# A change to a kernel

A Trainium2 kernel in raw Bass. Each change is traced through the code before it is run; then its result is given, and at the end why.

## The inputs

From the reference program:

~~~python
D_MODEL = 1024
BATCH = 1
SEQ = 256
DEPTH = 1
DEC_BATCH = 8
DEC_SEQ = 8
PAST_LEN = 2048
PAGE_SIZE = 128
HGRN_HEADS = 4
HGRN_DK = 128
HGRN_DV = 128
GLA_HEADS = 4
GLA_DK = 64
GLA_DV = 128
GLA_GATE_RANK = 16
GLA_GATE_NORMALIZER = 16.0
CHUNK = 16
N_EXPERTS = 32
TOP_K = 4
D_FF = D_MODEL
SWIGLU_LIMIT = 7.0
SWIGLU_ALPHA = 1.702
EPS = 1e-6
HK = HGRN_HEADS * HGRN_DK
HV = HGRN_HEADS * HGRN_DV
GK = GLA_HEADS * GLA_DK
GV = GLA_HEADS * GLA_DV
SPLITS = (HK, HK, HV, HV, GK, GK, GV, GLA_GATE_RANK, GV, D_MODEL, D_MODEL)
P_TOTAL = HK + HK + HV + HV + GK + GK + GV + GLA_GATE_RANK + GV + D_MODEL + D_MODEL
kernel_name = "hgrn2_gla_gated_merge_moe_adaln_step"
_drawn_inputs = setup_inputs
def setup_inputs(seed: int = 0) -> dict:
    key = jax.random.key(seed)
    ks = jax.random.split(key, 32)
    def nrm(k, shape, s):
        return jax.random.normal(k, shape, jnp.float32) * s
    D = D_MODEL
    return {
        "x_prompt": nrm(ks[0], (BATCH, SEQ, D), 1.0),
        "x_sample": nrm(ks[1], (DEC_BATCH, DEC_SEQ, D), 1.0),
        "c_prompt": nrm(ks[2], (BATCH, D), 1.0),
        "c_sample": nrm(ks[3], (DEC_BATCH, D), 1.0),
        "state_hgrn": nrm(ks[4], (DEPTH, DEC_BATCH, HGRN_HEADS, HGRN_DK, HGRN_DV), 0.1),
        "state_gla": nrm(ks[5], (DEPTH, DEC_BATCH, GLA_HEADS, GLA_DK, GLA_DV), 0.1),
        "ada_w": nrm(ks[6], (DEPTH, D, 6 * D), 0.5 * D ** -0.5),
        "ada_b": nrm(ks[7], (DEPTH, 6 * D), 0.01),
        "norm1_g": 1.0 + nrm(ks[8], (DEPTH, D), 0.02),
        "norm2_g": 1.0 + nrm(ks[9], (DEPTH, D), 0.02),
        "w_in": nrm(ks[10], (DEPTH, D, P_TOTAL), D ** -0.5),
        "hgrn_lb": 1.0 + nrm(ks[11], (DEPTH + 1, HK), 0.1),
        "hgrn_norm_g": 1.0 + nrm(ks[12], (DEPTH, HGRN_DV), 0.02),
        "gla_gate_w2": nrm(ks[13], (DEPTH, GLA_GATE_RANK, GK), GLA_GATE_RANK ** -0.5),
        "gla_gate_b": nrm(ks[14], (DEPTH, GK), 0.01),
        "gla_norm_g": 1.0 + nrm(ks[15], (DEPTH, GLA_DV), 0.02),
        "w_branch_h": nrm(ks[16], (DEPTH, HV, D), HV ** -0.5),
        "w_branch_g": nrm(ks[17], (DEPTH, GV, D), GV ** -0.5),
        "w_out": nrm(ks[18], (DEPTH, D, D), D ** -0.5),
        "router_w": nrm(ks[19], (DEPTH, D, N_EXPERTS), D ** -0.5),
        "router_b": nrm(ks[20], (DEPTH, N_EXPERTS), 0.01),
        "exp_w_gu": nrm(ks[21], (DEPTH, N_EXPERTS, D, 2 * D_FF), D ** -0.5),
        "exp_b_gu": nrm(ks[22], (DEPTH, N_EXPERTS, 2 * D_FF), 0.01),
        "exp_w_dn": nrm(ks[23], (DEPTH, N_EXPERTS, D_FF, D), D_FF ** -0.5),
        "exp_b_dn": nrm(ks[24], (DEPTH, N_EXPERTS, D), 0.01),
        "final_g": 1.0 + nrm(ks[25], (D,), 0.02),
    }
def setup_inputs(seed=0):
    import zlib
    import numpy as np
    out = dict(_drawn_inputs(seed))
    spreads = {}
    factors = {'norm2_g': 3.266,
     'hgrn_norm_g': 8.0,
     'gla_gate_b': 8.0,
     'gla_norm_g': 8.0,
     'router_b': 5.639,
     'exp_b_gu': 8.0,
     'exp_b_dn': 61.337,
     'final_g': 7.611}
    for name, (base, spread) in spreads.items():
        noise = np.random.default_rng([zlib.crc32(name.encode()), seed]).standard_normal(out[name].shape)
        drawn = base * np.exp(spread * noise) if base else spread * noise
        out[name] = __import__('jax').numpy.asarray(drawn.astype(out[name].dtype))
    for name, factor in factors.items():
        out[name] = (out[name] * factor).astype(out[name].dtype)
    return out
~~~

## The kernel

This version passes the check below. Parts that the changes do not touch are left out, as marked.

~~~python
from contextlib import ExitStack
import numpy as np
import concourse.bass as bass
from concourse import mybir
F32 = mybir.dt.float32
BF16 = mybir.dt.bfloat16
I32 = mybir.dt.int32
ACT = mybir.ActivationFunctionType
ALU = mybir.AluOpType
AX = mybir.AxisListType.X
ds = bass.ds
P = 128
D = 1024
DC = D // P
TP, NSEQ, TSQ = 256, 8, 8
T = TP + NSEQ * TSQ
TILES = [(0, 128), (128, 128), (256, 64)]
NROW = 1 + NSEQ
H = 4
RANK = 16
E = 32
TOPK = 4
CAP = 32
CH = 32
NCH = TP // CH
MAXEXTRA = TOPK * T // CAP
NI = E + MAXEXTRA + 1
NTHR = -(-T // CAP)
EPS = 1e-6
ROOT_SCALE = 1.0 / 32.0
LIMIT, ALPHA = 7.0, 1.702
GATE_NORM = 16.0
CLAMP = 40.0
NSLOT, SLOT = 12, 2048
NAHEAD = 8
GRP = P // CAP
HALF = D // GRP
LATE0 = 4808
ARENA = 21200
QT = T // 4
REC_BANKS = (0, 1, 2, 3, 4)
CONST_COLS = {}
def _constants():
    cols = []
    def put(name, a):
        b = np.zeros((P, a.shape[1]), np.float32)
        b[:a.shape[0]] = a
        CONST_COLS[name] = (sum(c.shape[1] for c in cols), a.shape[1])
        cols.append(b)
    i = np.arange(P)
    put("ident", np.eye(P))
    put("before", (i[:, None] < i[None, :]).astype(np.float32))
    put("mask_prompt", ((i[:, None] <= i[None, :]) & (i[:, None] // CH == i[None, :] // CH)).astype(np.float32))
    j = np.arange(NSEQ * TSQ)
    put("mask_sample", ((j[:, None] <= j[None, :]) & (j[:, None] // TSQ == j[None, :] // TSQ)).astype(np.float32))
    t = np.arange(T)
    first = np.where(t < TP, t % CH == 0, t % TSQ == 0)
    put("carry", np.tile(np.where(first, 0.0, 1.0), (P, 1)))
    put("seq", (j[:, None] // TSQ % 4 == np.arange(4)[None, :]).astype(np.float32))
    put("chunk", (i[:, None] // CH % 2 == np.arange(2)[None, :]).astype(np.float32))
    put("slot_no", np.tile(np.arange(P) % CAP, (P, 1)))
    put("item_no", np.tile(np.arange(NI), (P, 1)))
    e = np.arange(E)
    put("thr", np.tile(np.concatenate([[-1.0], CAP * np.arange(1, NTHR)]), (P, 1)))
# ... lines 65 to 67 left out
    put("rank_at", np.tile(rank_at, (E, 1)))
# ... lines 69 to 72 left out
    put("head_col", np.tile((np.arange(96 + P) == 96).astype(np.float32), (P, 1)))
    return np.concatenate(cols, 1)
CONSTS = _constants()
NCONST = CONSTS.shape[1]
VEC = {"ada_b": (0, 48), "norm1": (48, 8), "norm2": (56, 8), "final": (64, 8), "lb": (72, 8),
       "hgain": (80, 1), "ggain": (81, 1), "gla_b": (82, 2)}
NVEC = 84
GROUPS = [
# ... lines 81 to 88 left out
FILL = {(0, "a"): ["gq0"], (0, "b"): ["gq1"], (0, "c0"): ["gk0"],
# ... lines 90 to 94 left out
TOK = [f"tok{p}{q}" for q in range(2) for p in range(3)]
def _turns():
    def owned(names):
        return [(n, "s" if n[:2] in ("hi", "gv", "hf", "ma", "mb", "to", "ss") or n in ("logits", "lsh") or n[:-1] == "ada" else "v") for n in names]
    def blocks(g):
        return [b[0] for b in GROUPS[g][2]]
    first = ["ss1", "ada0", "adaT0"] + blocks(0) + ["ada1"] + blocks(1) + ["adaT1", "ada2", "adaT2"]
    out = [(n, o, (6 - (len(first) - 1 - i)) % 7) for i, (n, o) in enumerate(owned(first))]
    out += [(n, o, 5 + i % 2) for i, (n, o) in enumerate(owned(sum((FILL[k] for k in FILL if k[0] < 4), [])))]
    out += [(n, o, bank) for (n, o), bank in zip(owned(blocks(4)[:6]), (5, 6, 0, 1, 2, 3))]
# ... lines 105 to 115 left out
TURNS = _turns()
TURN = {name: n for n, (name, _, _) in enumerate(TURNS)}
def taken_count(n):
    return sum(1 for _, o, _ in TURNS[:n + 1] if o == TURNS[n][1])
def slot_plan():
    plan, used = [], 0
    last = [g[2][-1][0] for g in GROUPS]
# ... lines 123 to 133 left out
NPRE = len(PLAN)
GROUP_SLOT = [8, 20, 32, 36, 40, 44]
IT_SLOTS = 12
NLEAD = 3
SLOT0 = NPRE % NSLOT
def build(nc, a):
    ctx = ExitStack()
    with ctx:
        def sb(name, shape, dt=F32):
            return ctx.enter_context(nc.sbuf_tensor(name, shape, dt))
        def sem(name):
            return ctx.enter_context(nc.semaphore(name))
# ... lines 146 to 153 left out
        ones = sb("ones", [P, P])
        itemtab = sb("itemtab", [1, 2 * E + 1], I32)
        lbt = sb("lbt", [P, 3, H])
        big = arena[:, 0:6 * H * T]
        spot = [6 * H * T]
        def early(n):
            spot[0] += n
            assert spot[0] <= ARENA
            return arena[:, spot[0] - n:spot[0]]
# ... lines 163 to 176 left out
        def late(s):
            return arena[:, LATE0 + s * SLOT:LATE0 + (s + 1) * SLOT]
# ... lines 179 to 186 left out
        def cut(at, n):
            return bigv[:, at:at + n]
        HT = H * T
        def units(ap, n):
            return ap.rearrange("p (u t) -> p u t", u=n)
# ... lines 192 to 202 left out
        def C(name, rows=P):
            at, n = CONST_COLS[name]
            return consts[0:rows, at:at + n]
        def V(name):
            at, n = VEC[name]
            return vec[:, at:at + n]
        off = [0]
        def take(n):
            off[0] += n
            assert off[0] <= LATE0
            return arena[:, off[0] - n:off[0]]
        Sel = take(3 * CAP).rearrange("p (a j) -> p a j", a=3)
        SelW = take(3 * P).rearrange("p (a j) -> p a j", a=3)
        SelWT = take(T)
        gtok, h2g = take(HALF), take(HALF)
        gbuf, ubuf, sbuf_, actb = (take(HALF) for _ in range(4))
        OHI, ohi_from = take(NI), take(NI)
        assert off[0] <= 2 * HT
        off[0] = 2 * HT
        bgu = take(1024).bitcast(BF16)
        bdn = take(HALF)
        actT, dng = take(HALF), take(HALF)
        posI = take(3 * NI).rearrange("p (a i) -> p a i", a=3)
        wI = take(3 * NI).rearrange("p (a i) -> p a i", a=3)
        bsel = take(CAP // 2).bitcast(BF16)
        yacc = gates
# ... lines 229 to 231 left out
        def rtake(n, k=3):
            roff[0] += n * k
            assert roff[0] <= 6 * T
            return rt[:, roff[0] - n * k:roff[0]].rearrange("p (a e) -> p a e", a=k)
# ... lines 236 to 248 left out
        startrep = rtake(P, 1)
        frow = rtake(NI, 1)
        lower = ctx.enter_context(nc.psum_tensor("bank0", [P, 4, 512], F32))
        upper = ctx.enter_context(nc.psum_tensor("bank4", [P, 4, 512], F32))
        banks = [lower[:, g, :] for g in range(4)] + [upper[:, g, :] for g in range(4)]
# ... lines 254 to 289 left out
        selw_ready, selw_flipped, selw_copied = sem("selw_ready"), sem("selw_flipped"), sem("selw_copied")
        act_flipped, act_copied, dn_ready, dn_copied = sem("act_flipped"), sem("act_copied"), sem("dn_ready"), sem("dn_copied")
        scattered, summed = sem("scattered"), sem("summed")
        x3sq_ready, ss3_ready, scale3_ready, root3_ready, y_ready = (sem("x3sq_ready"), sem("ss3_ready"), sem("scale3_ready"),
# ... lines 294 to 297 left out
            def __init__(self, eng, sem_):
                self.eng, self.sem, self.n, self.base = eng, sem_, 0, 0
            def then_wait(self, ins):
                ins.then_inc(self.sem, 1)
                self.n += 1
                self.eng.wait_ge(self.sem, self.base + self.n)
        def wait_taken(eng, n):
            owner = TURNS[n][1]
            eng.wait_ge(taken[owner], taken_count(n))
        def bank_of(name):
            return banks[TURNS[TURN[name]][2]]
        def wait_filled(eng, name):
            eng.wait_ge(turn_filled, TURN[name] + 1)
        def landed(eng, n):
            eng.wait_ge(slot_landed[n % NSLOT], 16 * (n // NSLOT + 1))
        def item_slot(s):
            return (SLOT0 + s) % NSLOT
        def item_landed_count(s):
            return 16 * ((NPRE + s) // NSLOT + 1)
        def item_buffer(s, odd):
            return late(s) if odd and s < NAHEAD else ring[:, item_slot(s), :]
        def pair(n):
            return ring[:, n % NSLOT, :].rearrange("p (k c) -> p k c", k=2)
        HEADS = [(0, u, 0, u, 0, 128) for u in range(4)] + [(1, u, hh, 4 + 2 * u + hh, 64 * hh, 64)
                                                             for u in range(2) for hh in range(2)]
        UNITS = [(b, u) for b in range(2) for u in range(br[b]["n"])]
        FIRSTHEAD = [0, 1, 2, 3, 4, 6]
        def chunk_state(c):
            at = (c // 4 * 2 + c % 2) * P
            return banks[3 + c % 4 // 2][:, at:at + P]
        SCATTER = [4, 5, 6, 7, 0, 1, 2, 3]
        FEATURES = [2 * (n % GRP) + n // GRP for n in range(DC)]
        @block.sync
        def _(sp):
            n = 0
            def wait_slot(m):
                if m >= NSLOT:
                    kind, val = PLAN[m - NSLOT]
                    sp.wait_ge(slot_used if kind == "used" else turn_filled, val)
            def stream(src, dst):
                nonlocal n
                wait_slot(n)
                sp.dma_start(dst, src).then_inc(slot_landed[n % NSLOT], 16)
                n += 1
            def ada(i):
                for k in range(DC):
                    stream(a["ada_w"][0, k * P:(k + 1) * P, i * SLOT:(i + 1) * SLOT], ring[:, n % NSLOT, :])
            def w_in(gi):
                c0, w, _ = GROUPS[gi]
                assert n == GROUP_SLOT[gi]
                for s in range(4):
                    stream(a["w_in"][0, 2 * s * P:(2 * s + 2) * P, c0:c0 + w].rearrange("(k p) c -> p k c", p=P),
                           pair(n)[:, :, 0:w])
# ... lines 351 to 361 left out
            def load(e, s, odd):
                if s < DC:
                    src = a["exp_w_gu"][0, ds(e, 1), s * P:(s + 1) * P, :].rearrange("a p c -> p (a c)")
                    dst = item_buffer(s, odd)
                else:
                    k = 2 * (s - DC)
                    src = a["exp_w_dn"][0, ds(e, 1), k * P:(k + 2) * P, :].rearrange("a (k p) c -> p (a k) c", p=P)
                    dst = pair(item_slot(s))
                sp.dma_start(dst, src).then_inc(late_landed[s] if odd and s < NAHEAD else slot_landed[item_slot(s)], 16)
            def wait_read(s, last):
                if s == 7:
                    sp.wait_ge(gu_ready, last + 1)
                elif s == 11:
                    sp.wait_ge(dn_ready, last + 1)
                else:
                    sp.wait_ge(slot_used, last * 10 + (USED0 + (s if s < 7 else s - 1) + 1))
            def loads(e, slots, odd, last):
                for s in slots:
                    wait_read(s, last)
                    load(e, s, odd)
            def step_on(place, odd):
                last = last_item(place - 2)
                e = expert_at(place)
                loads(e, range(0, NLEAD), odd, last)
                loads(expert_at(place - 1), range(DC, IT_SLOTS), odd, last)
                loads(e, range(NLEAD, DC), odd, last)
            def expert_at(place):
                at = slice(place + E + 1, place + E + 2) if isinstance(place, int) else ds(place + (E + 1), 1)
                return sp.value_load(itemtab[0:1, at], min_val=0, max_val=E - 1)
            def last_item(e):
                at = slice(e + 1, e + 2) if isinstance(e, int) else ds(e + 1, 1)
                return sp.value_load(itemtab[0:1, at], min_val=1, max_val=NI - 1) - 1
            for s in range(IT_SLOTS):
                wait_slot(NPRE + s)
# ... lines 396 to 406 left out
            for s in range(6, NAHEAD):
                load(1, s, True)
            with sp.Fori(1, E // 2) as pairs:
                step_on(pairs * 2, False)
                step_on(pairs * 2 + 1, True)
# ... lines 412 to 417 left out
        def _(pool):
            def load_state(ui):
                b, u = UNITS[ui]
                buf = S0[:, ui % 2, :, :]
                if b == 0:
                    src = a["state_hgrn"][0, :, u, :, :].rearrange("b k v -> k b v")
                    pool.dma_start(buf, src).then_inc(state_landed[ui % 2], 16)
                else:
                    for hh in range(2):
                        src = a["state_gla"][0, :, 2 * u + hh, :, :].rearrange("b k v -> k b v")
                        pool.dma_start(buf[64 * hh:64 * hh + 64, :, :], src).then_inc(state_landed[ui % 2], 16)
# ... lines 429 to 462 left out
            for g in range(GRP):
                pool.dma_start(bdn[CAP * g:CAP * g + E, :], a["exp_b_dn"][0, :, g * HALF:(g + 1) * HALF])\
                    .then_inc(bdn_landed, 16)
        @block.tensor
        def _(pe):
            mm = nc.tensor.matmul
            ident = C("ident")
            slot = [0]
            def open_turn(name):
                n = TURN[name]
                bank = TURNS[n][2]
                last = [m for m in range(n) if TURNS[m][2] == bank]
                if last:
                    wait_taken(pe, last[-1])
                return banks[bank]
            def ada(i, between=None):
                b = open_turn(f"ada{i}")
                for k in range(DC):
                    if k == 4 and between:
                        between()
                    landed(pe, slot[0])
                    for g in range(4):
                        last = mm(b[32 * g:32 * g + 32, :], cpad[:, k, :], ring[:, slot[0] % NSLOT, g * 512:(g + 1) * 512],
                                  start=(k == 0), stop=(k == DC - 1))
                    last.then_inc(slot_used if k < DC - 1 else turn_filled, 1)
                    slot[0] += 1
            def ada_flip(i):
                b = open_turn(f"adaT{i}")
                wait_taken(pe, TURN[f"ada{i}"])
                for j in range(4):
                    last = nc.tensor.transpose(b[:, j * P:(j + 1) * P], modsb[:, j * P:(j + 1) * P], ident)
                last.then_inc(turn_filled, 1)
            def input_squares():
                pe.wait_ge(ones_set, 1)
                pe.wait_ge(xsq_summed, 1)
                b = open_turn("ss1")
                mm(b[:, 0:T], ones[:, :], hT[:, 0, :], start=True, stop=True).then_inc(turn_filled, 1)
# ... lines 500 to 539 left out
            def group(gi):
                for name, _, _ in GROUPS[gi][2]:
                    z_block(name)
            def fill(ui, place):
                for name in FILL.get((ui, place), []):
                    z_block(name)
# ... lines 546 to 551 left out
            def wait_rec_banks(upto):
                for o in "vs":
                    last = [n for n in range(upto) if TURNS[n][1] == o and TURNS[n][2] in REC_BANKS]
                    wait_taken(pe, last[-1])
            def wait_all_turns():
                for o in "vs":
                    pe.wait_ge(taken[o], sum(1 for _, x, _ in TURNS if x == o))
            bATT, bKD, bO, bU = banks[0], banks[1], banks[2], banks[3:5]
            def recurrence(bi):
                pe.wait_ge(ops_ready, bi + 1)
                pe.wait_ge(pads_set, 1)
                for ui, (b, u) in enumerate(UNITS):
# ... lines 564 to 569 left out
                    for p, (t0, tn) in enumerate(TILES):
                        last = nc.tensor.transpose(bKD[0:tn, p * P:(p + 1) * P], o["kd"][:, u, t0:t0 + tn], ident)
                    last.then_inc(kd_flipped, 1)
                    for (_, _, hh, n, p0, dk) in heads:
# ... lines 574 to 627 left out
            def spread_norms(half):
                pe.wait_ge(norms_done, half + 1)
                for g in range(4):
                    b = open_turn(f"nrm{4 * half + g}")
                    mm(b[:, 0:T], ident[CH * g:CH * g + CH, CH * g:CH * g + 1].broadcast_to([CH, P]),
                       small[CH * g:CH * g + CH, 0:T], start=True, stop=True, tile_position=(CH * g, 0))\
                        .then_inc(turn_filled, 1)
# ... lines 635 to 651 left out
            def branch(bi, f):
                s0 = slot[0]
                b = open_turn(f"{('bh', 'bg')[bi]}{f}")
                for k in range(H):
                    ins = mm(b[:, 0:T], pair(s0 + k // 2)[:, k % 2, f * P:(f + 1) * P], gates[:, 4 * bi + k, :],
                             start=(k == 0), stop=(k == H - 1))
                    if k == H - 1:
                        ins.then_inc(turn_filled, 1)
                    elif f == DC - 1 and k == 1:
                        ins.then_inc(slot_used, 1)
                if f == DC - 1:
                    slot[0] += 2
# ... lines 664 to 676 left out
            def raw_logits(f):
                pe.wait_ge(u_scaled, f + 1)
                ins = mm(banks[7][0:E, 0:T], rw[:, f, :], hT[:, f, :], start=(f == 0), stop=(f == DC - 1))
                if f == DC - 1:
                    ins.then_inc(turn_filled, 1)
            def quarter_sums(b, src, start, stop):
                for g in range(4):
                    ins = mm(b[CH * g:CH * g + CH, 0:QT], ones[:, 0:CH], src[:, g * QT:(g + 1) * QT], start=start, stop=stop,
                             tile_position=(0, CH * g))
                return ins
# ... lines 687 to 718 left out
            for g in range(4):
                b = open_turn(f"spread{g}")
                mm(b[:, 0:QT], ident[CH * g:CH * g + CH, CH * g:CH * g + 1].broadcast_to([CH, P]), r4[CH * g:CH * g + CH, :],
                   start=True, stop=True, tile_position=(CH * g, 0)).then_inc(turn_filled, 1)
            wait_taken(pe, TURN["lsh"])
# ... lines 724 to 729 left out
            for p, (t0, tn) in enumerate(TILES):
                last = mm(b[0:tn, p * E:(p + 1) * E], logT[:, t0:t0 + tn], ident[0:E, 0:E], start=False, stop=True,
                          skip_group_check=True)
            last.then_inc(turn_filled, 1)
            for q in range(2):
                for p, (t0, tn) in enumerate(TILES):
                    b = open_turn(f"tok{p}{q}")
                    for j in range(4):
                        if p == 0:
                            pe.wait_ge(h2_ready, 4 * q + j + 1)
                            pe.wait_ge(h2_samples, 4 * q + j + 1)
                        last = nc.tensor.transpose(b[0:tn, j * P:(j + 1) * P], hT[:, 4 * q + j, t0:t0 + tn], ident)
                    last.then_inc(turn_filled, 1)
            pe.wait_ge(sel_routed, 1)
# ... lines 744 to 751 left out
            def chunk(k):
                at = (k % 2) * P + (k // 2) * CAP
                return slice(at, at + CAP)
            def part(g):
                return slice(CAP * g, CAP * g + CAP)
            def columns(g):
                return slice(HALF * g, HALF * g + HALF)
            def gather(j):
                pe.wait_ge(sel_ready, j + 1)
                for p in range(3):
                    for g in range(GRP):
                        last = mm(banks[0][part(g), 0:HALF], Sel[:, p, :], h2tok[:, p, columns(g)],
                                  start=(p == 0), stop=(p == 2), tile_position=(0, CAP * g))
                last.then_inc(gathered, 1)
            def flip_gathered(j):
                pe.wait_ge(gtok_copied, j + 1)
                for x in range(2):
                    last = nc.tensor.transpose(banks[0][:, HALF + x * P:HALF + (x + 1) * P], gtok[:, x * P:(x + 1) * P], ident)
                last.then_inc(gtok_flipped, 1)
            def scatter(i, x):
                pe.wait_ge(summed, i * 2 + (x + 1))
                for g in range(GRP):
                    last = mm(upper[:, g, 0:T], dng[part(g), x * P:(x + 1) * P], SelWT[part(g), :],
                              start=True, stop=True, tile_position=(CAP * g, 0))
                last.then_inc(scattered, 1)
            def flip_weights(j):
                pe.wait_ge(selw_ready, j + 1)
                for p, (t0, tn) in enumerate(TILES):
                    last = nc.tensor.transpose(banks[3][:, t0:t0 + tn], SelW[0:tn, p, :], ident[0:tn, 0:tn])
                last.then_inc(selw_flipped, 1)
            def wait_weights(s, pairs, odd):
                if s >= NAHEAD:
                    pe.wait_ge(slot_landed[item_slot(s)], pairs * 32 + (16 * odd + item_landed_count(s)))
                elif odd:
                    pe.wait_ge(late_landed[s], pairs * 16 + 16)
                else:
                    pe.wait_ge(slot_landed[item_slot(s)], pairs * 16 + item_landed_count(s))
            def item(i, pairs, odd):
                pe.wait_ge(h2g_copied, i + 1)
                pe.wait_ge(bsel_ready, i + 1)
                out = banks[1][:, :].rearrange("p (m c) -> p m c", m=2)
                bias = bgu.rearrange("p (m c) -> p m c", m=2)
                for g in range(GRP):
                    mm(out[part(g), :, :], bsel[0:96, :], bias[0:96, :, columns(g)], start=True, stop=False,
                       tile_position=(0, CAP * g))
                for k in range(DC):
                    wait_weights(k, pairs, odd)
                    w = item_buffer(k, odd).rearrange("p (m c) -> p m c", m=2)
                    for g in range(GRP):
                        last = mm(out[part(g), :, :], h2g[:, chunk(k)], w[:, :, columns(g)], start=False, stop=(k == DC - 1),
                                  tile_position=(0, CAP * g))
                    last.then_inc(gu_ready if k == DC - 1 else slot_used, 1)
                gather(i + 1)
                pe.wait_ge(dn_copied, i + 1)
                pe.wait_ge(selw_copied, i + 1)
                scatter(i, 0)
                pe.wait_ge(act_ready, i + 1)
                for x in range(2):
                    last = nc.tensor.transpose(banks[2][:, x * P:(x + 1) * P], actb[:, x * P:(x + 1) * P], ident)
                last.then_inc(act_flipped, 1)
                flip_gathered(i + 1)
                pe.wait_ge(act_copied, i + 1)
                for k in range(DC):
                    if k % 2 == 0:
                        wait_weights(DC + k // 2, pairs, odd)
                    for g in range(GRP):
                        last = mm(banks[2][part(g), HALF:2 * HALF], actT[:, chunk(k)],
                                  pair(item_slot(DC + k // 2))[:, k % 2, columns(g)],
                                  start=(k == 0), stop=(k == DC - 1), tile_position=(0, CAP * g))
                    if k % 2:
                        last.then_inc(dn_ready if k == DC - 1 else slot_used, 1)
                    if k == 3:
                        scatter(i, 1)
                flip_weights(i + 1)
            X = NI
            b = open_turn("count")
            for s in range(3):
                mm(b[0:E, 0:2], sel[:, s, :], ones[:, 0:2], start=(s == 0), stop=False)
            mm(b[0:E, 1:2], C("tie", 1), ones[0:1, 0:1], start=False, stop=False)
            for s in range(3):
                mm(b[0:E, 2:2 + E], ones[:, 0:E], sel[:, s, :], start=False, stop=False)
            mm(b[0:E, 2:2 + E], ones[0:1, 0:E], C("tie", 1), start=False, stop=True).then_inc(turn_filled, 1)
            pe.wait_ge(keys_compared, 1)
            b = open_turn("order")
            mm(b[0:E, 0:1], smaller[0:E, 0, :], ones[0:E, 0:1], start=True, stop=True)
            for g in range(3):
                last = mm(b[0:E, 1 + g * E:1 + (g + 1) * E], ones[0:E, 0:E], smaller[0:E, 0, :], start=True, stop=True)
            last.then_inc(turn_filled, 1)
            wait_taken(pe, TURN["tok21"])
            gather(0)
            pe.wait_ge(nitems_ready, 1)
            pe.wait_ge(places_ready, 1)
            b = open_turn("place")
            mm(b[0:E, 0:1], places_upto[0:E, 0, 0:E], nitems[0:E, 0, :], start=True, stop=True)
            mm(b[0:E, 1:2], places_upto[0:E, 0, 1:E + 1], nitems[0:E, 0, :], start=True, stop=True)
            mm(b[0:1, 2:3 + E], nitems[0:E, 0, :], places_upto[0:E, 0, :], start=True, stop=True)
            mm(b[0:1, 3 + E:3 + 2 * E], C("e_col", E), at_place[0:E, 0, :], start=True, stop=True).then_inc(turn_filled, 1)
            flip_gathered(0)
            wait_taken(pe, TURN["place"])
            _, first = nc.values_load_multi_w_load_instructions(itemtab[0:1, 0:5], engines=[mybir.EngineType.PE],
                                                                min_val=0, max_val=NI - 1)
            pe.wait_ge(comb_ready, 1)
            b = open_turn("posT")
            for p, (t0, tn) in enumerate(TILES):
                last = nc.tensor.transpose(b[0:E, t0:t0 + tn], posm[0:tn, p, :], ident[0:tn, 0:tn])
            last.then_inc(turn_filled, 1)
            flip_weights(0)
            pe.wait_ge(ohi_ready, 1)
            b = open_turn("xitems")
            mm(b[0:96, X:2 * X], place_of[0:E, 0, :], ohi_from[0:E, :], start=True, stop=True)
            mm(b[:, 0:X], startrep[0:E, 0, :], ohi_from[0:E, :], start=True, stop=True).then_inc(turn_filled, 1)
            wait_taken(pe, TURN["xitems"])
            b = open_turn("xpos")
            for p, (t0, tn) in enumerate(TILES):
                last = mm(b[0:tn, p * X:(p + 1) * X], posT[:, t0:t0 + tn], OHI[0:E, :], start=True, stop=True)
            last.then_inc(turn_filled, 1)
            pe.wait_ge(selw_copied, 1)
            b = open_turn("xcomb")
            for p, (t0, tn) in enumerate(TILES):
                last = mm(b[0:tn, p * X:(p + 1) * X], SelWT[0:E, t0:t0 + tn], OHI[0:E, :], start=True, stop=True)
            last.then_inc(turn_filled, 1)
            wait_all_turns()
            def first_item(e):
                at = slice(e, e + 1) if isinstance(e, int) else ds(e, 1)
                return pe.value_load(itemtab[0:1, at], min_val=0, max_val=NI - 1)
            for x in range(4):
                with pe.Fori(first[x], first[x + 1]) as i:
                    item(i, x // 2, x % 2)
            with pe.Fori(1, E // 4) as fours:
                _, n = nc.values_load_multi_w_load_instructions(itemtab[0:1, ds(fours * 4, 5)], engines=[mybir.EngineType.PE],
                                                                min_val=0, max_val=NI - 1)
                for x in range(4):
                    with pe.Fori(n[x], n[x + 1]) as i:
                        item(i, fours * 2 + x // 2, x % 2)
            count = first_item(E)
            pe.wait_ge(dn_copied, count + 1)
            pe.wait_ge(selw_copied, count + 1)
            pe.wait_ge(h2g_copied, count + 1)
            scatter(count, 0)
            for g in range(GRP):
                last = mm(banks[g][:, 0:T], dng[part(g), P:2 * P], SelWT[part(g), :], start=True, stop=True,
                          tile_position=(CAP * g, 0))
            last.then_inc(scattered, 1)
            for n in range(8):
                pe.wait_ge(x3sq_ready, n + 1)
                last = quarter_sums(banks[SCATTER[0]], hT[:, FEATURES[n], :], n == 0, n == 7)
            last.then_inc(ss3_ready, 1)
            pe.wait_ge(r4_ready, 2)
            for g in range(4):
                last = mm(lower[:, g, 0:QT], ident[CH * g:CH * g + CH, CH * g:CH * g + 1].broadcast_to([CH, P]),
                          r4[CH * g:CH * g + CH, :], start=True, stop=True, tile_position=(CH * g, 0))
            last.then_inc(scale3_ready, 1)
        @block.scalar
        def _(act):
            S = Steps(act, scalar_step)
            A = nc.scalar.activation
            act.dma_start(cT, a["cT"]).then_inc(c_landed, 16)
            act.dma_start(xT[:, :, :], a["xT"]).then_inc(x_landed, 16)
            act.dma_start(consts[:, :], a["consts"]).then_inc(consts_landed, 16)
            act.dma_start(vec[:, :], a["vec"]).then_inc(consts_landed, 16)
            act.wait_ge(c_landed, 16)
            A(csig, cT, ACT.Sigmoid).then_inc(csig_ready, 1)
            act.wait_ge(x_landed, 16)
            A(hT[:, :, :], xT[:, :, :], ACT.Square, scale=ROOT_SCALE).then_inc(xsq_ready, 1)
            def copy_mod(i):
                wait_filled(act, f"ada{i}")
                if i:
                    wait_taken(act, TURN[f"adaT{i - 1}"])
                A(modsb, bank_of(f"ada{i}")[:, :], ACT.Copy).then_inc(taken["s"], 1)
            act.wait_ge(lbexp_wanted, 1)
            A(lbt[:, 0:2, :], lbt[:, 0:2, :], ACT.Exp).then_inc(lbexp_ready, 1)
            wait_filled(act, "ss1")
            A(small[:, 0:T], bank_of("ss1")[:, 0:T], ACT.Sqrt, bias=C("eps")).then_inc(taken["s"], 1)
            copy_mod(0)
            scratch, sig_names = [0], []
            def sig_scratch(name):
                m = scratch[0]
                wait_filled(act, name)
                if m >= 2:
                    wait_taken(act, TURN[sig_names[m - 2]])
                else:
                    act.wait_ge(h_ready, 4)
                sig_names.append(name)
                A(small[:, (m % 2) * T:(m % 2 + 1) * T], bank_of(name)[:, 0:T], ACT.Sigmoid).then_inc(sig_ready, 1)
                scratch[0] += 1
# ... lines 937 to 941 left out
            def branch_exps(bi):
                o = br[bi]
                w0 = 3 * bi
                if bi == 0:
                    act.wait_ge(exp_wanted, 1)
                    A(o["D"], o["D"], ACT.Ln).then_inc(exp_ready, 1)
                for j, (dst, sign) in enumerate((("D", 1.0), ("qs", 1.0), ("D", -1.0), ("D", 1.0))):
                    src = "D" if j < 3 else "B"
                    act.wait_ge(exp_wanted, w0 + (2, 3, 3, 4)[j])
                    if j == 2:
                        act.wait_ge(exp_ready, 6 + 1 if bi else 3)
                    A(o[dst], o[src], ACT.Exp, scale=sign).then_inc(exp_ready, 1)
            branch_exps(0)
            copy_mod(1)
            def copy_v(name, at):
                p = int(name[2])
                wait_filled(act, name)
                if p < 2:
                    ins = A(vtok[:, p, at:at + 512], bank_of(name)[:, :], ACT.Copy)
                else:
                    for h in range(2):
                        ins = A(vtok[0:64, p, at + h * 256:at + (h + 1) * 256], bank_of(name)[64 * h:64 * h + 64, 0:256], ACT.Copy)
                ins.then_inc(taken["s"], 1)
            for p in range(3):
# ... lines 966 to 969 left out
            def empty(name):
                if name[:2] == "gv":
                    copy_v(name, 512)
                elif name[:2] == "gg":
                    sig_scratch(name)
                elif name[:2] == "mb":
                    wait_filled(act, name)
                    A(mb[:, int(name[2]), :], bank_of(name)[:, 0:T], ACT.Sigmoid).then_inc(taken["s"], 1)
                elif name == "low1":
                    act.wait_ge(low_wanted, 1)
                    S.then_wait(A(br[1]["D"], br[1]["D"], ACT.Exp))
                    A(br[1]["D"], br[1]["D"], ACT.Ln, bias=1.0).then_inc(low_ready, 1)
            def fill(ui, *places):
                for place in places:
                    for name in FILL.get((ui, place), []):
                        empty(name)
            def recurrence(bi):
                for ui, (b, u) in enumerate(UNITS):
# ... lines 988 to 991 left out
                    if ui:
                        act.wait_ge(su_ready, heads[0][3])
                    A(kdtok[:, 0:2, :].rearrange("p a b -> p (a b)"), banks[1][:, 0:2 * P], ACT.Copy)
                    A(kdtok[0:64, 2, :], banks[1][0:64, 2 * P:3 * P], ACT.Copy).then_inc(kd_copied, 1)
                    fill(ui, "a", "u", "b")
                    for h in heads:
# ... lines 998 to 1003 left out
            def sigmoid_ma(f):
                wait_filled(act, f"ma{f}")
                A(ma[:, f, :], bank_of(f"ma{f}")[:, 0:T], ACT.Sigmoid).then_inc(taken["s"], 1)
# ... lines 1007 to 1012 left out
                sigmoid_ma(f)
            recurrence(1)
            empty("mb6")
            empty("mb7")
            act.wait_ge(root_wanted, 2)
            A(small[:, 0:T], small[:, 0:T], ACT.Sqrt).then_inc(root_ready, 1)
            for f in range(DC):
                act.wait_ge(x_updated, f + 1)
                if f >= 3:
                    act.wait_ge(x2sq_added, f - 2)
                A(sq[f % 2 + 1 if f else 0], xT[:, f, :], ACT.Square, scale=ROOT_SCALE).then_inc(x2sq_ready, 1)
                if f == 4:
                    wait_filled(act, "lsh")
                    A(lsh, bank_of("lsh")[0:NROW, 0:E], ACT.Copy).then_inc(taken["s"], 1)
            wait_filled(act, "logits")
            A(logT, bank_of("logits")[0:E, 0:T], ACT.Copy).then_inc(taken["s"], 1)
            wait_filled(act, "ss2")
            A(r4, bank_of("ss2")[:, 0:QT], ACT.Sqrt, bias=C("eps")).then_inc(taken["s"], 1)
            for f in range(DC):
                act.wait_ge(h2_scaled, f // 2 + 1)
                A(hT[:, f, 0:TP], hT[:, f, 0:TP], ACT.Identity, bias=modT[:, 24 + f, 0:1]).then_inc(h2_ready, 1)
            act.wait_ge(rexp_wanted, 1)
            A(comb, comb, ACT.Exp).then_inc(rexp_ready, 1)
            for q in range(2):
                for p, (t0, tn) in enumerate(TILES):
                    wait_filled(act, f"tok{p}{q}")
                    A(h2tok[0:tn, p, q * 512:(q + 1) * 512], bank_of(f"tok{p}{q}")[0:tn, :], ACT.Copy).then_inc(taken["s"], 1)
            def copy_gathered(j):
                act.wait_ge(gathered, j + 1)
                A(gtok, banks[0][:, 0:HALF], ACT.Copy).then_inc(gtok_copied, 1)
            def copy_flipped(j):
                act.wait_ge(gtok_flipped, j + 1)
                A(h2g, banks[0][:, HALF:2 * HALF], ACT.Copy).then_inc(h2g_copied, 1)
            def copy_weights(flips):
                act.wait_ge(selw_flipped, flips)
                A(SelWT, banks[3][:, 0:T], ACT.Copy).then_inc(selw_copied, 1)
            def item(i):
                act.wait_ge(gate_clamped, i + 1)
                A(sbuf_, gbuf, ACT.Sigmoid, scale=ALPHA).then_inc(swish_ready, 1)
                copy_gathered(i + 1)
                act.wait_ge(act_flipped, i + 1)
                A(actT, banks[2][:, 0:HALF], ACT.Copy).then_inc(act_copied, 1)
                copy_flipped(i + 1)
                act.wait_ge(dn_ready, i + 1)
                A(dng, banks[2][:, HALF:2 * HALF], ACT.Copy).then_inc(dn_copied, 1)
                copy_weights(i + 2)
            copy_gathered(0)
            copy_flipped(0)
            copy_weights(1)
            act.wait_ge(bdn_landed, 16 * GRP)
            A(dng, bdn, ACT.Copy).then_inc(dn_copied, 1)
            wait_taken(act, TURN["place"])
            count = act.value_load(itemtab[0:1, E:E + 1], min_val=E, max_val=NI - 1)
            with act.Fori(0, count) as i:
                item(i)
            for n in range(8):
                act.wait_ge(x3_updated, n + 1)
                A(hT[:, FEATURES[n], :], xT[:, FEATURES[n], :], ACT.Square, scale=ROOT_SCALE).then_inc(x3sq_ready, 1)
            act.wait_ge(ss3_ready, 1)
            A(r4, banks[SCATTER[0]][:, 0:QT], ACT.Sqrt, bias=C("eps")).then_inc(root3_ready, 1)
        @block.vector
        def _(dve):
            S = Steps(dve, vector_step)
            step = S.then_wait
            TT, TS, STT = nc.vector.tensor_tensor, nc.vector.tensor_scalar, nc.vector.scalar_tensor_tensor
            nc.vector.memset(ones[:, :], 1.0).then_inc(ones_set, 1)
            step(nc.vector.memset(cpad, 0.0))
            nc.vector.memset(vtok[64:128, 2, :], 0.0)
            nc.vector.memset(attT[64:128, :, TP:T], 0.0).then_inc(pads_set, 1)
            dve.wait_ge(csig_ready, 1)
            TT(cpad[:, :, 0:NROW], cT, csig, ALU.mult).then_inc(cond_ready, 1)
            dve.wait_ge(xsq_ready, 1)
            step(TT(hT[:, 0:4, :], hT[:, 0:4, :], hT[:, 4:8, :], ALU.add))
            step(TT(hT[:, 0:2, :], hT[:, 0:2, :], hT[:, 2:4, :], ALU.add))
            TT(hT[:, 0, :], hT[:, 0, :], hT[:, 1, :], ALU.add).then_inc(xsq_summed, 1)
            dve.wait_ge(consts_landed, 32)
            lb2 = V("lb").rearrange("p (l h) -> p l h", l=2)
            step(TT(lbt[:, 2, :], lb2[:, 0, :], lb2[:, 1, :], ALU.max))
            TT(lbt[:, 0:2, :], lb2, lbt[:, 2:3, :].broadcast_to([P, 2, H]), ALU.subtract).then_inc(lbexp_wanted, 1)
            dve.wait_ge(lbexp_ready, 1)
            step(TT(lbt[:, 2, :], lbt[:, 0, :], lbt[:, 1, :], ALU.add))
            step(nc.vector.reciprocal(lbt[:, 2, :], lbt[:, 2, :]))
            step(TT(lbt[:, 0, :], lbt[:, 0, :], lbt[:, 2, :], ALU.mult))
            step(TS(lbt[:, 1, :], lbt[:, 0, :], -1.0, 1.0, ALU.mult, ALU.add))
            def add_mod_bias(i):
                wait_filled(dve, f"adaT{i}")
                v = bank_of(f"adaT{i}")[:, :].rearrange("p (j g r) -> p j g r", j=4, g=4)[:, :, :, 0:NROW]
                o = modT[:, 16 * i:16 * i + 16, :].rearrange("p (g j) r -> p j g r", j=4)
                bias = V("ada_b")[:, 16 * i:16 * i + 16].rearrange("p (g j) -> p j g", j=4).unsqueeze(3)\
                    .broadcast_to([P, 4, 4, NROW])
                TT(o, v, bias, ALU.add).then_inc(taken["v"], 1)
            def gain(at, name):
                return STT(modT[:, at:at + 8, :], modT[:, at:at + 8, :], 1.0,
                           V(name).unsqueeze(2).broadcast_to([P, 8, NROW]), ALU.add, ALU.mult)
# ... lines 1107 to 1119 left out
            def spread(row):
                return row.unsqueeze(1).broadcast_to([P, DC, T])
# ... lines 1122 to 1130 left out
            def gated(name, dst, factor):
                m = scratch[0]
                dve.wait_ge(sig_ready, m + 1)
                STT(dst, bank_of(name)[:, 0:T], factor, small[:, (m % 2) * T:(m % 2 + 1) * T], ALU.mult, ALU.mult)\
                    .then_inc(taken["v"], 1)
                scratch[0] += 1
# ... lines 1137 to 1148 left out
                def wait_exp():
                    got[0] += 1
                    dve.wait_ge(exp_ready, got[0])
# ... lines 1152 to 1157 left out
                def parts(ap):
                    return [ap[:, :, 0:TP].rearrange("p u (c t) -> p u c t", t=CH),
                            ap[:, :, TP:T].rearrange("p u (c t) -> p u c t", t=TSQ)]
                Bp, Dp = parts(o["B"]), parts(o["D"])
                def against(pos, flip):
                    for x, (b, d, t) in enumerate(zip(Bp, Dp, (CH, TSQ))):
                        at = (t - 1) if pos == "last" else t // 2 - 1
                        ref = b[:, :, :, at:at + 1].broadcast_to([P, n, NCH, t])
                        ins = TT(d, ref, b, ALU.subtract) if flip else TT(d, b, ref, ALU.subtract)
                    return ins
# ... lines 1168 to 1211 left out
            def fill(ui, *places):
                for place in places:
                    for name in FILL.get((ui, place), []):
                        empty(name)
            def mask_chunks(bi, n):
                if n:
                    dve.wait_ge(u_ready, n)
                wait_taken(dve, TURN["gv2" if bi else "hi2"])
                for p in range(2):
                    ins = TT(vmask[bi][p], vtok[:, p, n * P:(n + 1) * P].unsqueeze(1).broadcast_to([P, 2, P]),
                             C("chunk").unsqueeze(2).broadcast_to([P, 2, P]), ALU.mult)
                ins.then_inc(vmask_ready, 1)
            def mask_sequences(bi, n):
                if n:
                    dve.wait_ge(su_ready, n)
                wait_taken(dve, TURN["gv2" if bi else "hi2"])
                TT(vblk[:, :, :], vtok[0:64, 2, n * P:(n + 1) * P].unsqueeze(1).broadcast_to([64, 4, P]),
                   C("seq", 64).unsqueeze(2).broadcast_to([64, 4, P]), ALU.mult).then_inc(vblk_ready, 1)
# ... lines 1230 to 1274 left out
            def norm_roots(half):
                dve.wait_ge(o_summed, 4 * half + 4)
                TS(small[:, 0:T], banks[7][:, 0:T], 1.0 / P, EPS, ALU.mult, ALU.add).then_inc(root_wanted, 1)
            def norm_inverse(half):
                dve.wait_ge(root_ready, half + 1)
                nc.vector.reciprocal(small[:, 0:T], small[:, 0:T]).then_inc(norms_done, 1)
            def normalise(half):
                for n in range(4 * half, 4 * half + 4):
                    wait_filled(dve, f"nrm{n}")
                    TT(gates[:, n, :], gates[:, n, :], bank_of(f"nrm{n}")[:, 0:T], ALU.mult).then_inc(taken["v"], 1)
            def merge_first(f):
                wait_filled(dve, f"bh{f}")
                TT(merged[:, f, :], ma[:, f, :], bank_of(f"bh{f}")[:, 0:T], ALU.mult).then_inc(taken["v"], 1)
# ... lines 1288 to 1307 left out
            def split_bias(part):
                if part == 0:
                    dve.wait_ge(bgu_landed, 48)
                    step(TS(bgu[0:96, :], bguf, 1.0, None, ALU.mult))
                elif part == 1:
                    step(TT(bguf, bguf, bgu[0:96, :], ALU.subtract))
                elif part == 2:
                    TS(bgu[32:64, :], bguf[32:64, :], 1.0, None, ALU.mult)
                    step(TS(bgu[64:96, :], bguf[64:96, :], 1.0, None, ALU.mult))
                elif part == 3:
                    step(TT(bguf[64:96, :], bguf[64:96, :], bgu[64:96, :], ALU.subtract))
                    step(TS(bgu[64:96, :], bguf[64:96, :], 1.0, None, ALU.mult))
# ... lines 1320 to 1410 left out
            b = bank_of("place")
            TS(itemtab[0:1, 0:2 * E + 1], b[0:1, 2:3 + 2 * E], 1.0, None, ALU.mult)
            TS(bounds[0:E, 0, :], b[0:E, 0:2], 1.0, None, ALU.mult).then_inc(taken["v"], 1)
            dve.wait_ge(taken["v"], taken_count(TURN["place"]))
# ... lines 1415 to 1423 left out
            X = NI
# ... lines 1425 to 1440 left out
            def col(tab, p, j):
                return tab[:, p, j:j + 1] if isinstance(j, int) else tab[:, p, ds(j, 1)]
            def select(j):
                for p in range(3):
                    ins = TS(Sel[:, p, :], C("slot_no")[:, 0:CAP], col(posI, p, j), None, ALU.is_equal)
                ins.then_inc(sel_ready, 1)
            def select_bias(j):
                c = OHI[0:96, j:j + 1] if isinstance(j, int) else OHI[0:96, ds(j, 1)]
                TS(bsel[0:96, :], ones[0:96, 0:CAP], c, None, ALU.mult).then_inc(bsel_ready, 1)
            def add_scattered(i, x):
                dve.wait_ge(scattered, i * 2 + (x + 1))
                acc = yacc[:, :, :].rearrange("p (g x) t -> p g x t", x=2)[:, :, x, :]
                TT(acc, acc, upper[:, :, 0:T], ALU.add).then_inc(summed, 1)
            def item(i):
                dve.wait_ge(gathered, i + 1)
                select(i + 1)
                dve.wait_ge(gu_ready, i + 1)
                TS(gbuf, banks[1][:, 0:HALF], LIMIT, None, ALU.min).then_inc(gate_clamped, 1)
                step(TS(ubuf, banks[1][:, HALF:2 * HALF], -LIMIT, LIMIT, ALU.max, ALU.min))
                step(STT(ubuf, ubuf, 1.0, gbuf, ALU.add, ALU.mult))
                dve.wait_ge(swish_ready, i + 1)
                TT(actb, ubuf, sbuf_, ALU.mult).then_inc(act_ready, 1)
                add_scattered(i, 0)
                for p in range(3):
                    ins = TS(SelW[:, p, :], C("slot_no"), col(posI, p, i), col(wI, p, i), ALU.is_equal, ALU.mult)
                ins.then_inc(selw_ready, 1)
                select_bias(i + 1)
                add_scattered(i, 1)
            PER_ITEM = 2
            n0 = S.n
            count = dve.value_load(itemtab[0:1, E:E + 1], min_val=E, max_val=NI - 1)
            with dve.Fori(0, count) as i:
                S.base = i * PER_ITEM
                item(i)
                assert S.n == n0 + PER_ITEM
            S.base = (count - 1) * PER_ITEM
            dve.wait_ge(summed, count * 2 + 1)
            def samples(ap):
                return ap.rearrange("p c (b t) -> p c b t", t=TSQ)
# ... lines 1480 to 1501 left out
def kernel(**inputs):
    import numpy as _np
    import concourse.bacc as _bacc
    from concourse import mybir as _mybir
    from concourse.bass_utils import run_bass_kernel_spmd as _run
    def fm(v):
        return _np.asarray(v).reshape(-1, P).T
# ... lines 1509 to 1531 left out
    aps = {k: nc.dram_tensor(f"in_{k}", v.shape, _mybir.dt.from_np(v.dtype), kind="ExternalInput").ap()
           for k, v in arrays.items()}
    for k, s in outs.items():
        aps[k] = nc.dram_tensor(f"out_{k}", s, _mybir.dt.float32, kind="ExternalOutput").ap()
# ... lines 1536 to 1541 left out
~~~

## The check

Each version is built for the chip and then run in the instruction-level simulator with its race detector on. The run must end, and the outputs must be finite and agree with the reference within bounds. A version can fail by a data race, a semaphore race, a deadlock, NaN or inf, wrong values, a read of memory that it has not written, or a refusal by the build. The simulator fills memory that was never written with NaN and refuses most reads of bytes that still belong to an earlier tile.

## Change 1, to the kernel above

~~~diff
--- before.py
+++ after.py
@@ -807,11 +807,12 @@
                 scatter(i, 0)
                 pe.wait_ge(act_ready, i + 1)
                 for x in range(2):
-                    last = nc.tensor.transpose(banks[2][:, x * P:(x + 1) * P], actb[:, x * P:(x + 1) * P], ident)
-                last.then_inc(act_flipped, 1)
+                    nc.tensor.transpose(banks[2 + x][:, x * T:x * T + P], actb[:, x * P:(x + 1) * P], ident)\
+                        .then_inc(act_flipped, 1)
                 flip_gathered(i + 1)
-                pe.wait_ge(act_copied, i + 1)
                 for k in range(DC):
+                    if k < 2:
+                        pe.wait_ge(act_copied, i * 2 + (k + 1))
                     if k % 2 == 0:
                         wait_weights(DC + k // 2, pairs, odd)
                     for g in range(GRP):
@@ -848,7 +849,7 @@
             mm(b[0:1, 3 + E:3 + 2 * E], C("e_col", E), at_place[0:E, 0, :], start=True, stop=True).then_inc(turn_filled, 1)
             flip_gathered(0)
             wait_taken(pe, TURN["place"])
-            _, first = nc.values_load_multi_w_load_instructions(itemtab[0:1, 0:5], engines=[mybir.EngineType.PE],
+            _, first = nc.values_load_multi_w_load_instructions(itemtab[0:1, 0:E // 2 + 1], engines=[mybir.EngineType.PE],
                                                                 min_val=0, max_val=NI - 1)
             pe.wait_ge(comb_ready, 1)
             b = open_turn("posT")
@@ -874,15 +875,14 @@
             def first_item(e):
                 at = slice(e, e + 1) if isinstance(e, int) else ds(e, 1)
                 return pe.value_load(itemtab[0:1, at], min_val=0, max_val=NI - 1)
-            for x in range(4):
+            for x in range(E // 2):
                 with pe.Fori(first[x], first[x + 1]) as i:
                     item(i, x // 2, x % 2)
-            with pe.Fori(1, E // 4) as fours:
-                _, n = nc.values_load_multi_w_load_instructions(itemtab[0:1, ds(fours * 4, 5)], engines=[mybir.EngineType.PE],
-                                                                min_val=0, max_val=NI - 1)
-                for x in range(4):
-                    with pe.Fori(n[x], n[x + 1]) as i:
-                        item(i, fours * 2 + x // 2, x % 2)
+            _, second = nc.values_load_multi_w_load_instructions(itemtab[0:1, E // 2:E + 1], engines=[mybir.EngineType.PE],
+                                                                 min_val=0, max_val=NI - 1)
+            for x in range(E // 2):
+                with pe.Fori(second[x], second[x + 1]) as i:
+                    item(i, E // 4 + x // 2, x % 2)
             count = first_item(E)
             pe.wait_ge(dn_copied, count + 1)
             pe.wait_ge(selw_copied, count + 1)
@@ -1050,8 +1050,9 @@
                 act.wait_ge(gate_clamped, i + 1)
                 A(sbuf_, gbuf, ACT.Sigmoid, scale=ALPHA).then_inc(swish_ready, 1)
                 copy_gathered(i + 1)
-                act.wait_ge(act_flipped, i + 1)
-                A(actT, banks[2][:, 0:HALF], ACT.Copy).then_inc(act_copied, 1)
+                for x in range(2):
+                    act.wait_ge(act_flipped, i * 2 + (x + 1))
+                    A(actT[:, x * P:(x + 1) * P], banks[2 + x][:, x * T:x * T + P], ACT.Copy).then_inc(act_copied, 1)
                 copy_flipped(i + 1)
                 act.wait_ge(dn_ready, i + 1)
                 A(dng, banks[2][:, HALF:2 * HALF], ACT.Copy).then_inc(dn_copied, 1)
~~~

### Trace

1. Hunks in order.
- H1 (PE `item`): the two `actb` transposes go to `banks[2][:, 0:128]` (x=0) and `banks[3][:, 320:448]` (x=1); each increments `act_flipped`.
- H2 (PE `item`): the single `act_copied` wait becomes waits for 2i+1 at k=0 and 2i+2 at k=1.
- H3 (PE): `first` loads `itemtab[0:1, 0:17]`, 17 values instead of 5.
- H4 (PE): 16 static `Fori` loops over `first`, then `second` loads `itemtab[0:1, 16:33]`, then 16 more loops; the `fours` loop goes.
- H5 (ACT `item`): two copies into the halves of `actT`, waits on `act_flipped` 2i+1 and 2i+2, each incrementing `act_copied`.

2. Constants. CAP=32, GRP=4, HALF=256, T=320. Columns 320:448 lie within the 512 fp32 of bank 3 and are disjoint from `banks[3][:, 0:T]`, used by `flip_weights`. Transpose output in PSUM, ACT read from PSUM and write to SBUF: the operands are legal. PSUM and SBUF use do not grow.

3. Counts. `act_flipped` rises by 2 per item; ACT waits 1, 2 at i=0, 11, 12 at i=5, 2·count−1 and 2·count at the last. `act_copied` likewise rises by 2 and PE waits the same values. Each semaphore has one incrementing engine. The Trainium skill ("TensorE: Matmul & The Clock Gate") states that matmuls start and end in program order, so value 2i+1 belongs to the x=0 transpose. For `act_copied`, the two copies are issued on one FIFO queue, the second behind its own wait. No printed line outside `item` waits on either semaphore. The removed waits are both replaced; the removed `fours` loop held no waits of its own.

4. Does the down matmul read `actT` before it is copied? `chunk(k)` starts at `(k % 2) * P + (k // 2) * CAP`: k=0 reads 0:32, k=1 128:160, k=2 32:64, k=7 224:256. Even k reads the x=0 half, covered by the wait at k=0; odd k reads the x=1 half, covered at k=1. The contents of `actT` are the same as before. The overwrite of `actT` in item i+1 follows `act.wait_ge(dn_ready, i + 1)`, which comes from the k=7 matmul. Closed in both directions.

5. Bank 2. PE writes 0:128 at x=0; ACT reads it after `act_flipped` 2i+1. The next PE write to bank 2 is the k=0 matmul into 256:512, behind `act_copied` 2i+1. Between them PE writes only bank 3 and bank 0 (`flip_gathered`). The earlier ACT read of `banks[2][:, HALF:2 * HALF]` is finished before the transpose through `pe.wait_ge(dn_copied, i + 1)`: the initial `dng` copy gives 1, item i−1 gives i+1. `start=(k == 0)` opens the group per quadrant after the transpose, and no bank 2 transpose falls inside it. The Trainium skill ("PSUM — Partial Sum Buffer") requires guarding by bank and quadrant, not by address; these waits meet that.

6. Bank 3, the new access. Can the x=1 transpose collide with ACT's `A(SelWT, banks[3][:, 0:T], ACT.Copy)`? `selw_copied` is 1 after `copy_weights(1)` and i+1 after item i−1's `copy_weights(i + 1)`. PE passes `pe.wait_ge(selw_copied, i + 1)` before `scatter(i, 0)`, ahead of the transpose. The next such copy waits `selw_flipped` i+2, raised at the end of item i. For i=0, earlier turns on bank 3 are taken through `wait_all_turns()`. No overlap is possible.

7. Can `flip_weights(i + 1)` write bank 3 while ACT still reads 320:448? It is issued after the k loop, so after `act_copied` 2i+2 at k=1. The next x=1 transpose is later still. After the last item, `mm(banks[g][:, 0:T], ...)` with g=3 follows `selw_copied` count+1 and the last k=1 wait. DVE's `item` reads `banks[1]` and `upper` only. Bank 3 stays with one engine at a time.

8. A cycle? ACT order: `gate_clamped`, `gathered` i+2, `act_flipped` 2i+1, 2i+2, `gtok_flipped` i+2, `dn_ready`. PE raises `gathered`, both `act_flipped`, then `flip_gathered` waits `gtok_copied` i+2, which ACT gave before the `act_flipped` waits. `gtok_flipped` is raised before PE waits on `act_copied`. Each wait has its producer earlier on the other engine.

9. Loop mapping. Old: expert place 4·fours+x gets pairs = place//2, odd = place%2. New first half: place x, pairs x//2 (0..7). Second half: place 16+x, pairs `E // 4 + x // 2` = 8..15, odd x%2; place 31 gives pairs 15, odd 1, as before (fours=7, x=3: 14+1). Bounds `first[0..16]` and `second[0..16]` are `itemtab` 0..16 and 16..32, inside the 65 entries, all start items below NI=73. `wait_weights` at place 16, s=8: 8·32 + `item_landed_count(8)`, the value the old loop formed at run time. `itemtab` is read after `wait_taken(pe, TURN["place"])`, unchanged, and the DVE write `TS(itemtab[0:1, 0:2 * E + 1], ...)` covers all 17 entries.

10. Registers and code size. Before, PE held 5 values, then 5 more plus `fours`. Now 17 values are loaded in one call and live from `wait_taken` through the first loops; `second` adds 17, used only after `first` is finished. Each loop also needs `i` and temporaries for `i + 1`, `i * 2 + (k + 1)`; the `pairs` expressions become constants, which removes temporaries. The peak is about 17 plus a few if dead values are released, about 34 plus a few if not. On the register count per sequencer, or a limit on values per multi-load, the Trainium skill does not say. `item` is emitted 32 times instead of 8; that enlarges the PE stream, and for a size limit the Trainium skill does not say either. The build call in `kernel` is left out. This suspicion stays open and cannot be followed to a failure from printed lines.

11. Weighing. No fault is certain on any schedule. Counts, data and loop indices agree with the old version. The riskiest new access is the transpose into `banks[3][:, 320:448]`, closed before by `pe.wait_ge(selw_copied, i + 1)` and after by `pe.wait_ge(act_copied, i * 2 + (k + 1))` at k=1. The one possible fault is a build refusal over the 17-value loads, which would be met first if it exists. On the printed lines the forecast is a pass, with that refusal as the main risk.

Verdict before the run: it passes the check (chance of passing: 66 in 100).

### Result

The version passed the check.

## Why change 1 passed

A near version failed with a data race:

~~~text
PsumBankConflict: PSUM bank conflict (core 0): Activation READ(bank0) and the earlier PE WRITE(bank0) both use PSUM bank 2, partitions 0-31, and nothing orders them: the earlier instruction is PE instruction #1012 and engine Activation is only synchronized with PE instructions through #1011.
Prior Instruction I-2102 :  PE Matmult out=[dt.float32@bank0_set+1152:[[2048, 128], [1, 128]]] in=[dt.float32@consts_set:[[1341, 128], [1, 128]], dt.float32@arena_set+2208:[[21200, 128], [1, 128]]] start_tensor_calc=True stop_tensor_calc=True is_transpose=True tile_size=(128, 128) tile_position=(0, 0)  update:S[act_flipped]++1
[cut]
~~~

From that version to this one:

~~~diff
--- before.py
+++ after.py
@@ -808,5 +808,5 @@
                 pe.wait_ge(act_ready, i + 1)
                 for x in range(2):
-                    nc.tensor.transpose(banks[2][:, x * P:(x + 1) * P], actb[:, x * P:(x + 1) * P], ident)\
+                    nc.tensor.transpose(banks[2 + x][:, x * T:x * T + P], actb[:, x * P:(x + 1) * P], ident)\
                         .then_inc(act_flipped, 1)
                 flip_gathered(i + 1)
@@ -1053,5 +1053,5 @@
                 for x in range(2):
                     act.wait_ge(act_flipped, i * 2 + (x + 1))
-                    A(actT[:, x * P:(x + 1) * P], banks[2][:, x * P:(x + 1) * P], ACT.Copy).then_inc(act_copied, 1)
+                    A(actT[:, x * P:(x + 1) * P], banks[2 + x][:, x * T:x * T + P], ACT.Copy).then_inc(act_copied, 1)
                 copy_flipped(i + 1)
                 act.wait_ge(dn_ready, i + 1)
~~~

The weakest place is the first copy into `actT`, which now starts after `act.wait_ge(act_flipped, i * 2 + (x + 1))` at 2i+1, when only the x=0 transpose is known to be complete. The deciding rule is in the Trainium skill, "PSUM — Partial Sum Buffer": two engines on one bank and quadrant collide even at disjoint columns, so the guard goes by bank. The message applies the same rule.

`banks[2 + x][:, x * T:x * T + P]` keeps it right: the second transpose goes to bank 3, columns 320:448, so nothing writes bank 2 during that copy. Bank 3 is free through `pe.wait_ge(selw_copied, i + 1)` before and the `act_copied` wait at k=1 after.

The near version wrote both halves to `banks[2][:, x * P:(x + 1) * P]`. I-2102 is a transpose that updates `act_flipped`, at offset 1152 = 2·512 + 128 of `bank0`: bank 2, x=1, PE #1012. The Activation read, synchronized only through #1011, is the x=0 copy: the x=1 copy waits for #1012 itself, and the `dng` copy waits for `dn_ready`, raised later. The original kernel also used bank 2 twice, protected by the single `last.then_inc(act_flipped, 1)` after both transposes. By that page such an overlap gives status 1004 and wrong reads on trn2; not run on a chip.

The trace in hindsight. Steps 5 to 7 decided it: between `act_flipped` 2i+1 and `act_copied` 2i+1 PE writes only banks 3 and 0, and bank 3 is guarded on both sides. The pass settles the doubt of step 10: the build accepted the two 17-value loads and the 32 copies of `item`. Step 10 leaned on the left-out build call, and step 6 for i=0 on the partly left-out `_turns` behind `wait_all_turns()`.

To carry over. When one semaphore increment after several PE writes into PSUM is split into one per write, check that each early reader's bank and quadrant gets no later PE write until its copy is signalled; disjoint columns do not suffice. A PE write moved to another bank must be ordered, here by waits, against the other engines' reads and writes of that bank and quadrant, before and after.
